# A change to a kernel

A Trainium2 kernel in Tile. Each change is traced through the code before it is run; then its result is given, and at the end why.

## The inputs

From the reference program:

~~~python
D_MODEL = 1024
BATCH = 1
SEQ = 1024
DEPTH = 2
N_MIXERS = 2
SSD_D_INNER = 2 * D_MODEL
SSD_HEAD_DIM = 64
SSD_N_HEADS = SSD_D_INNER // SSD_HEAD_DIM
SSD_N_GROUPS = 4
SSD_HEADS_PER_GROUP = SSD_N_HEADS // SSD_N_GROUPS
SSD_D_STATE = 128
SSD_D_CONV = 4
SSD_CHUNK = 128
SSD_CONV_DIM = SSD_D_INNER + 2 * SSD_N_GROUPS * SSD_D_STATE
SSD_D_IN_PROJ = SSD_D_INNER + SSD_CONV_DIM + SSD_N_HEADS
ATT_HEAD_DIM = 64
ATT_HEADS_PER_GROUP = 8
ATT_PATTERNS = ((128, 1), (512, 4), (2048, 16))
ATT_N_GROUPS = len(ATT_PATTERNS)
ATT_QKV_DIM = ATT_N_GROUPS * 3 * ATT_HEADS_PER_GROUP * ATT_HEAD_DIM
ATT_OUT_DIM = ATT_HEADS_PER_GROUP * ATT_HEAD_DIM
ROPE_THETA = 500000.0
ROPE_DIM = ATT_HEAD_DIM // 4
MOE_N_GROUPS = 4
MOE_EXPERTS_PER_GROUP = 8
MOE_N_EXPERTS = MOE_N_GROUPS * MOE_EXPERTS_PER_GROUP
MOE_TOP_K = 2
MOE_HIDDEN = 512
MOE_BLOCK = 128
DEEPNORM_ALPHA = (2 * DEPTH) ** 0.25
DEEPNORM_BETA = (8 * DEPTH) ** -0.25
LN_EPS = 1e-5
RMS_EPS = 1e-5
NEG_INF = -1e30
~~~

The reference program's inputs, by name, type and shape:

~~~text
x: float32 [1, 1024, 1024]
positions: int32 [1, 1024]
ssd_w_in: float32 [1, 1024, 5152]
ssd_conv_w: float32 [1, 4, 3072]
ssd_conv_b: float32 [1, 3072]
ssd_dt_bias: float32 [1, 32]
ssd_a_log: float32 [1, 32]
ssd_d: float32 [1, 32]
ssd_norm_w: float32 [1, 2048]
ssd_w_out: float32 [1, 2048, 1024]
attn_w_qkv: float32 [1, 1024, 4608]
attn_w_o: float32 [1, 512, 1024]
ln_g: float32 [2, 2, 1024]
ln_b: float32 [2, 2, 1024]
moe_w_router_group: float32 [2, 1024, 4]
moe_b_router_group: float32 [2, 4]
moe_w_router_expert: float32 [2, 1024, 32]
moe_b_router_expert: float32 [2, 32]
moe_w_gate: float32 [2, 32, 1024, 512]
moe_w_up: float32 [2, 32, 1024, 512]
moe_w_down: float32 [2, 32, 512, 1024]
~~~

## The kernel

This version passes the check below. Parts that the changes do not touch are left out, as marked.

~~~python
import math
from contextlib import ExitStack
import numpy as np
import concourse.bass as bass
import concourse.tile as tile
from concourse import mybir
from concourse.masks import make_identity
from concourse._compat import with_exitstack
F32 = mybir.dt.float32
F32R = mybir.dt.float32r
I32 = mybir.dt.int32
BF = mybir.dt.bfloat16
# ... lines 13 to 15 left out
PSUM = bass.MemoryType.PSUM
DRAM = bass.MemoryType.DRAM
P = 128
D = 1024
T = 1024
NT = T // P
KD = D // P
NH = 32
INNER = 2048
CONVD = 3072
ALPHA = 4.0 ** 0.25
EPS = 1e-5
LAG = 1
# ... lines 29 to 34 stand in the diff
    t0, step = run
    return dap(ap, t0 * per * width + base, [[step * per * width, P], [1, width]])
class Pools:
    def __init__(self, rest, **names):
        self.rest, self.names = rest, names
    def tile(self, shape, dtype, name, **kw):
        return self.names.get(name, self.rest).tile(shape, dtype, name=name, **kw)
class Threads:
    def __init__(self):
        self.now, self.live = 0.0, []
    def add(self, gen, rank):
        at = sum(it[3] <= rank for it in self.live)
        self.live.insert(at, [gen, self.now, None, rank])
    def run(self):
        while self.live:
            best = None
            for it in self.live:
                if it[2] is not None and not it[2]():
# ... lines 53 to 57 left out
                if best is None or it[1] < best[1]:
                    best = it
            assert best is not None, "every thread waits"
# ... lines 61 to 71 left out
class Common:
    def __init__(self, nc, pool):
# ... lines 74 to 80 left out
        nc.gpsimd.affine_select(out=self.striu_b, in_=self.ones_b, compare_op=ALU.is_gt, fill=0.0, base=0,
                                pattern=[[1, P]], channel_multiplier=-1)
        self.down = pool.tile([P, 12], F32, name="down")
        nc.gpsimd.iota(self.down[:, 0:4], pattern=[[-1, 4]], base=4, channel_multiplier=0,
                       allow_small_or_imprecise_dtypes=True)
        nc.gpsimd.iota(self.down[:, 4:12], pattern=[[-1, 8]], base=8, channel_multiplier=0,
# ... lines 87 to 89 left out
        self.iotap = pool.tile([P, P], F32, name="iotap")
        nc.gpsimd.iota(self.iotap, pattern=[[1, P]], base=0, channel_multiplier=0,
                       allow_small_or_imprecise_dtypes=True)
        self.iota = self.iotap[:, 0:32]
        self.triu = pool.tile([P, P], F32, name="triu")
        nc.gpsimd.affine_select(out=self.triu, in_=self.ones, compare_op=ALU.is_ge, fill=0.0, base=0,
                                pattern=[[1, P]], channel_multiplier=-1)
def split(nc, hi, lo, src):
    nc.scalar.activation(hi, src, AF.Copy)
    nc.vector.tensor_sub(lo, src, hi.bitcast(F32))
def mm3(nc, out, sh, sl, mh, ml, first, last):
    nc.tensor.matmul(out, lhsT=sh, rhs=mh, start=first, stop=False)
    nc.tensor.matmul(out, lhsT=sh, rhs=ml, start=False, stop=False)
    nc.tensor.matmul(out, lhsT=sl, rhs=mh, start=False, stop=last)
def layer_norm(nc, cm, pool, dst, src, g, b, last=False):
    st = pool.tile([P, 2, 6], F32, name="ln_st", bufs=2)
    for i in range(2):
        nc.vector.bn_stats(st[:, i, :], src[:, i * 512:(i + 1) * 512])
# ... lines 108 to 111 left out
    if last:
        nc.vector.scalar_tensor_tensor(src, src, mv[:, 0:1], g, op0=ALU.subtract, op1=ALU.mult)
        nc.vector.scalar_tensor_tensor(dst, src, mv[:, 3:4], b, op0=ALU.mult, op1=ALU.add)
        return
    nc.vector.scalar_tensor_tensor(mv[:, 2:3], mv[:, 0:1], -1.0, mv[:, 3:4], op0=ALU.mult, op1=ALU.mult)
    nc.scalar.activation(src, src, AF.Identity, scale=mv[:, 3:4], bias=mv[:, 2:3])
    nc.vector.tensor_mul(src, src, g)
    nc.gpsimd.tensor_tensor(dst, src, b, op=ALU.add)
def ssd_phase(tc, cm, x, w_in, conv_w, conv_b, dt_bias, a_log, d_skip, norm_w, w_out, ln_g, ln_b, router):
# ... lines 121 to 125 left out
    with ctx:
        cp = ctx.enter_context(tc.tile_pool(name="a_const", bufs=1, reuse_waits="tile"))
        lp = ctx.enter_context(tc.tile_pool(name="a_late", bufs=2, reuse_waits="tile"))
        ep = ctx.enter_context(tc.tile_pool(name="a_early", bufs=2, reuse_waits="tile"))
        sp = ctx.enter_context(tc.tile_pool(name="a_scan", bufs=2, reuse_waits="tile"))
        sp = Pools(sp, **{n: lp for n in "acc yh yl rs rstd ln_st ln_mv".split()},
                   **{n: ep for n in "BT CT xs zs cv_t cv_v".split()})
        wp = Pools(ep, xth=lp, xtl=lp)
        dr = ctx.enter_context(tc.tile_pool(name="a_dram", bufs=1, space=DRAM))
        ps = ctx.enter_context(tc.tile_pool(name="a_ps", bufs=1, reuse_waits="tile", space=PSUM))
        def pmm(shape, name="mm", bufs=3):
            return ps.tile(shape, F32, name=name, bufs=bufs)
        cw = cp.tile([P, P], F32, name="cw")
        rows = sp.tile([P, P], F32, name="cv_t", bufs=2)
        nc.gpsimd.memset(rows, 0.0)
        nc.sync.dma_start(rows[0:96], conv_w.rearrange("j (t p) -> (j t) p", p=P))
        nc.sync.dma_start(rows[96:120], conv_b.rearrange("(t p) -> t p", p=P))
        pt = pmm([P, 512], "tr", 1)
        nc.tensor.transpose(pt[:, :P], rows, cm.ident)
        nc.scalar.activation(cw, pt[:, :P], AF.Copy, scale=0.5)
# ... lines 146 to 148 left out
        pt = pmm([P, 512], "tr", 1)
        nc.tensor.transpose(pt[:, :16], rows2, cm.ident[:16, :16])
        nc.scalar.activation(nwt, pt[:, :16], AF.Copy)
# ... lines 152 to 162 left out
        lng = cp.tile([P, D], F32, name="lng")
        nc.gpsimd.dma_start(lng, dap(ln_g, 0, [[0, P], [1, D]]))
        lnb = cp.tile([P, D], F32, name="lnb")
        nc.gpsimd.dma_start(lnb, dap(ln_b, 0, [[0, P], [1, D]]))
        wdr = sp.tile([P, KD, NH], F32, name="cv_v", bufs=2)
        nc.sync.dma_start(wdr, w_in[:, 5120:5152].rearrange("(k p) n -> p k n", p=P))
        wdh = cp.tile([P, KD, NH], F32R, name="wdh")
        wdl = cp.tile([P, KD, NH], F32R, name="wdl")
# ... lines 171 to 174 left out
        def prep(h):
            xh = wp.tile([P, KD, 512], F32R, name="xth", bufs=1)
            xl = wp.tile([P, KD, 512], F32R, name="xtl", bufs=1)
            st["x", h] = (xh, xl)
            for c in range(4):
                xt = sp.tile([P, D], F32, name="E", bufs=2)
                nc.sync.dma_start(xt, x[(4 * h + c) * P:(4 * h + c + 1) * P, :])
                for q in range(2):
                    pt = pmm([P, 4, P], "tr", 1)
                    for k in range(4):
                        nc.tensor.transpose(pt[:, k, :], xt[:, (4 * q + k) * P:(4 * q + k + 1) * P], cm.ident)
                    split(nc, xh[:, 4 * q:4 * q + 4, c * P:(c + 1) * P],
                          xl[:, 4 * q:4 * q + 4, c * P:(c + 1) * P], pt)
                    yield 500, 0
        def times(h):
            xh, xl = st["x", h]
            N4 = [P, 4, NH]
            pd = pmm([NH, 512], "sm", 1)
            for k in range(KD):
                mm3(nc, pd, wdh[:, k, :], wdl[:, k, :], xh[:, k, :], xl[:, k, :], k == 0, k == KD - 1)
# ... lines 195 to 200 left out
            def small(name, **kw):
# ... lines 202 to 241 left out
        def load(src):
            wr = wp.tile([P, src.shape[0] // P, src.shape[1]], F32, name="wr", bufs=3)
            nc.sync.dma_start(wr, src.rearrange("(k p) n -> p k n", p=P))
            return wr
        def wsplit(wr):
            wh = wp.tile(list(wr.shape), F32R, name="wh", bufs=2)
            wl = wp.tile(list(wr.shape), F32R, name="wl", bufs=2)
            split(nc, wh, wl, wr)
            return wh, wl
        def scaled(g, ns):
            wr = load(w_out[512 * g:512 * g + 512, ns])
# ... lines 253 to 256 left out
        def ftile(h, w):
            xh, xl = st["x", h]
            wh, wl = w
# ... lines 260 to 291 left out
        def out_unit(h, g, n, w):
            ns = slice(n * 256, (n + 1) * 256)
            wh, wl = w
# ... lines 295 to 305 left out
        def stream():
# ... lines 307 to 321 left out
            def raw(i):
                if i >= len(gemms):
                    return None
                u = gemms[i]
                if u[0] == "out":
                    return scaled(u[2], slice(u[3] * 256, u[3] * 256 + 256))
                c0 = 512 * u[2] + u[3] * P if u[0] == "z" else INNER + u[3] * P
                return load(w_in[:, c0:c0 + P])
            raws = {0: raw(0), 1: raw(1)}
# ... lines 331 to 367 left out
        def scan(h, g, lat):
# ... lines 369 to 379 left out
            S = {}
            def front(c):
                cc = slice(c * P, (c + 1) * P)
# ... lines 383 to 392 left out
                px = pmm([P, 4, P], "tr", 1)
# ... lines 394 to 398 left out
                nc.vector.tensor_tensor(xr, px.rearrange("p f (s q) -> p (f s) q", s=2),
                                        dt[:, c, gh, None].to_broadcast([P, 8, 64]), op=ALU.mult)
# ... lines 401 to 403 left out
                if not (h == 1 and c == 3):
                    xrd = sp.tile([P, 8, 64], F32, name="xrd", bufs=2)
                    nc.gpsimd.tensor_tensor(xrd, xr, dte[:, c, gh, None].to_broadcast([P, 8, 64]), op=ALU.mult)
                for e in range(8):
                    nc.scalar.activation(E[:, e, :], E[:, e, :], AF.Relu, scale=-1.0,
                                         bias=cs[:, c, 8 * g + e:8 * g + e + 1])
                nc.scalar.activation(E, E, AF.Exp, scale=-1.0)
                nc.vector.tensor_tensor(E, E, cb[:, None, :].to_broadcast([P, 8, P]), op=ALU.mult)
                S[c] = E, ecs, zc, xr, xrd
            def middle(c):
                cc = slice(c * P, (c + 1) * P)
                E, ecs, zc, xr, xrd = S[c]
                first = h == 0 and c == 0
                if xrd is not None:
                    pst = pmm([P, 512], "st", 1)
                    nc.tensor.matmul(pst, lhsT=Bt[:, c, :], rhs=xrd, start=True, stop=True)
                if not first:
# ... lines 421 to 428 left out
                if first:
                    nc.vector.tensor_copy(H[g], pst)
                elif xrd is not None:
                    H3 = H[g].rearrange("p (e q) -> p e q", e=8)
                    nc.gpsimd.tensor_tensor(H3, H3, dec[:, c, gh, None].to_broadcast([P, 8, 64]), op=ALU.mult)
                    nc.vector.tensor_tensor(H[g], H[g], pst, op=ALU.add)
                y = sp.tile([P, 4, P], F32, name="y", bufs=2)
                if not first:
# ... lines 437 to 441 left out
                if not first:
# ... lines 443 to 451 left out
                S[c] = yh, yl, sq
            def back(c):
                yh, yl, sq = S.pop(c)
                pr = pmm([P, 1], "sm", 1)
                nc.tensor.matmul(pr, lhsT=sq[:, 0], rhs=onesm[:, 0:1], start=True, stop=True)
                rs = sp.tile([P, 1], F32, name="rs", bufs=2)
                nc.scalar.activation(rs, pr, AF.Copy, bias=4 * EPS)
                rstd = sp.tile([P, 1], F32, name="rstd", bufs=10)
                nc.gpsimd.tensor_tensor(rstd, rs, cm.mhalf, op=ALU.pow)
                Y.append((yh, yl, rstd))
# ... lines 462 to 471 left out
        def done(h, c):
            a = acc[h, c]
            layer_norm(nc, cm, sp, a, a, lng, lnb, h == 1)
            yield 0, 7000
            yield from st["emit"](4 * h + c, a, lambda: sp.tile([P, 4, P], F32, name="yh", bufs=5),
                                  lambda: pmm([P, 4, P], "tr", 1), lambda s: pmm(s, "sm", 1), cp)
        def last_weights():
            wh = wp.tile([P, 4, D], F32R, name="xth", bufs=1)
            wl = wp.tile([P, 4, D], F32R, name="xtl", bufs=1)
            for n in range(4):
                ns = slice(n * 256, (n + 1) * 256)
                split(nc, wh[:, :, ns], wl[:, :, ns], scaled(3, ns))
            return wh, wl
        def last(c, wh, wl):
            yield lambda: len(st["y", 1, 3]) > c and "streamed" in st
            yh, yl, rstd = st["y", 1, 3][c]
            for n in range(2):
                ns = slice(n * 512, (n + 1) * 512)
                po = pmm([P, 512])
                for k in range(4):
                    mm3(nc, po, yh[:, k, :], yl[:, k, :], wh[:, k, ns], wl[:, k, ns], k == 0, k == 3)
# ... lines 493 to 509 left out
class Router:
    def __init__(self, tc, cm, pool, keep, dram, layer, runs, w_rg, b_rg, w_re, b_re):
        nc = tc.nc
        self.tc, self.nc, self.cm, self.pool, self.runs = tc, nc, cm, pool, runs
        wr = pool.tile([P, KD, 36], F32, name=f"rw{layer}")
        nc.sync.dma_start(wr[:, :, 0:4], w_rg.rearrange("(k p) n -> p k n", p=P))
        nc.sync.dma_start(wr[:, :, 4:36], w_re.rearrange("(k p) n -> p k n", p=P))
        self.w = wr
# ... lines 518 to 521 left out
        self.lg = pool.tile([P, NT, 36], F32, name=f"lg{layer}")
        self.gates = keep.tile([P, 2, NT], F32, name=f"gates{layer}")
        self.X = dram.tile([T, D], F32, name=f"X{layer}")
        self.rid = pool.tile([P, NT, 2], F32, name=f"rid{layer}")
        for i, (t0, step) in enumerate(runs):
            nc.gpsimd.iota(self.rid[:, i, :], pattern=[[1, 2]], base=2 * t0 + 1, channel_multiplier=2 * step,
                           allow_small_or_imprecise_dtypes=True)
        self.acc = pool.tile([P, 32], F32, name=f"acc{layer}")
        self.key = pool.tile([P, 2, NT], F32, name=f"key{layer}")
        self.prefix = pool.tile([P, 9, 32], BF, name=f"prefix{layer}")
        nc.gpsimd.memset(self.prefix[:, 0, :], 0.0)
    def tile(self, i, a, half, pt, pl):
        nc = self.nc
        nc.sync.dma_start(token_rows(self.X, self.runs[i], D), a)
        hs = []
        for q in range(2):
            p = pt()
# ... lines 539 to 545 stand in the diff
            hs.append(h)
        yield 900, 1500
        lg = pl([P, 36])
        for k in range(KD):
            nc.tensor.matmul(lg, lhsT=hs[k // 4][:, k % 4, :], rhs=self.w[:, k, :], start=k == 0, stop=k == KD - 1)
        nc.vector.tensor_tensor(self.lg[:, i, :], lg, self.bias, op=ALU.add)
        yield 1700, 6000
    def group(self, i0, n, tmp, half, pp):
        nc, cm = self.nc, self.cm
        V = nc.vector
# ... lines 556 to 561 left out
        def b4(a, m):
            return a[:, :, None].to_broadcast([P, n, m])
        def first(vals, mx, down, m):
            k = t(m)
            V.tensor_tensor(k, vals, b4(mx, m), op=ALU.is_equal)
            V.tensor_tensor(k, k, down[:, None, :].to_broadcast([P, n, m]), op=ALU.mult)
            mk = t()
            V.tensor_reduce(mk, k, axis=AX.X, op=ALU.max)
            V.tensor_tensor(k, k, b4(mk, m), op=ALU.is_equal)
            return k
        gm = t()
        V.tensor_reduce(gm, gl, axis=AX.X, op=ALU.max)
        ohg = first(gl, gm, cm.down[:, 0:4], 4)
        s4 = t(4, 8)
        V.tensor_tensor(s4, el, ohg[:, :, :, None].to_broadcast([P, n, 4, 8]), op=ALU.mult)
# ... lines 577 to 579 left out
        V.tensor_reduce(m1, sel, axis=AX.X, op=ALU.max)
        oh1 = first(sel, m1, cm.down[:, 4:12], 8)
# ... lines 582 to 584 left out
        V.tensor_reduce(m2, sel2, axis=AX.X, op=ALU.max)
        oh2 = first(sel2, m2, cm.down[:, 4:12], 8)
        A = []
        for oh in (oh1, oh2):
            a = t(4, 8)
            V.tensor_tensor(a, ohg[:, :, :, None].to_broadcast([P, n, 4, 8]),
                            oh[:, :, None, :].to_broadcast([P, n, 4, 8]), op=ALU.mult)
            A.append(a.rearrange("p i g e -> p i (g e)"))
        Ab = tmp.tile([P, 4, 32], BF, name="rAb", bufs=1)[:, :n]
        V.tensor_tensor(Ab, A[0], A[1], op=ALU.add)
# ... lines 595 to 600 left out
        oc, R = [], []
        for k in range(2):
# ... lines 603 to 606 left out
            oc.append(half()[:, :n])
            V.tensor_tensor(oc[k], cm.iotap[:, None, :].to_broadcast([P, n, P]), b4(sl, P), op=ALU.is_equal)
            R.append(f)
            V.tensor_tensor(f, A[k], self.rid[:, i0:i0 + n, k, None].to_broadcast([P, n, 32]), op=ALU.mult)
        pi = t(32)
        V.scalar_tensor_tensor(pi, cm.iota[:, None, :].to_broadcast([P, n, 32]), 1024.0, pos, op0=ALU.mult, op1=ALU.add)
        yield 0, 2000
        pr = pp([P, 32])
        for k in range(2):
            for i in range(n):
                nc.tensor.matmul(pr, lhsT=oc[k][:, i, :], rhs=R[k][:, i, :], start=k + i == 0, stop=k == 1 and i == n - 1)
        if i0:
            V.tensor_tensor(self.acc, self.acc, pr, op=ALU.add)
        else:
            V.tensor_copy(self.acc, pr)
        for k in range(2):
            V.tensor_tensor(A[k], A[k], pi, op=ALU.mult)
            V.tensor_reduce(self.key[:, k, i0:i0 + n], A[k], axis=AX.X, op=ALU.add)
        ge = t(4)
        V.tensor_tensor(ge, gl, b4(gm, 4), op=ALU.subtract)
        nc.scalar.activation(ge, ge, AF.Exp)
        gw = t()
        V.tensor_reduce(gw, ge, axis=AX.X, op=ALU.add)
        V.reciprocal(gw, gw)
        ee = t(8)
        V.tensor_tensor(ee, sel, b4(m1, 8), op=ALU.subtract)
        nc.scalar.activation(ee, ee, AF.Exp)
        es = t()
        V.tensor_reduce(es, ee, axis=AX.X, op=ALU.add)
        V.reciprocal(es, es)
        V.tensor_tensor(ee, ee, b4(es, 8), op=ALU.mult)
        pw = []
        for oh in (oh1, oh2):
# ... lines 640 to 642 left out
            pw.append(w)
        sm = t()
        V.tensor_tensor(sm, pw[0], pw[1], op=ALU.add)
        V.reciprocal(sm, sm)
        V.tensor_tensor(sm, sm, gw, op=ALU.mult)
        for k in range(2):
            V.tensor_tensor(self.gates[:, k, i0:i0 + n], pw[k], sm, op=ALU.mult)
    def overflow(self, tmp, pp):
        nc, cm, V = self.nc, self.cm, self.nc.vector
# ... lines 652 to 655 left out
        V.tensor_scalar(gt, cm.iota[0:32, 1:8], 128.0, None, op0=ALU.mult)
        V.tensor_tensor(gt, gt, pc[:, 0:1].to_broadcast([32, 7]), op=ALU.is_lt)
        V.tensor_reduce(ex, gt, axis=AX.X, op=ALU.add)
        pc2 = pp([32, 2])
        nc.tensor.matmul(pc2[:, 0:1], lhsT=cm.triu[0:32, 0:32], rhs=ex, start=True, stop=True)
        M = tmp.tile([32, 33], F32, name="ov_m", bufs=1)
        V.tensor_tensor(M[:, 0:16], cm.iota[0:32, 0:16], pc2[:, 0:1].to_broadcast([32, 16]), op=ALU.is_ge)
        V.tensor_tensor(M[:, 16:32], M[:, 0:16], ex.to_broadcast([32, 16]), op=ALU.mult)
# ... lines 664 to 672 stand in the diff
        V.tensor_scalar(base, base, 128.0, None, op0=ALU.mult)
        return tab, base
    def rows(self, dst, tok, acc, tmp):
        V = self.nc.vector
        V.tensor_scalar(tmp, acc, 0.0, 2.0 * T + 1, op0=ALU.is_equal, op1=ALU.mult)
        V.scalar_tensor_tensor(dst, tmp, -1.0, acc, op0=ALU.add, op1=ALU.add)
        V.tensor_single_scalar(tok, dst, 1, op=ALU.arith_shift_right)
class Moe:
    def __init__(self, tc, cm, rt, layer, w_gate, w_up, w_down, ln_g, ln_b):
        self.tc, self.cm, self.rt, self.layer = tc, cm, rt, layer
        self.w_gate, self.w_up, self.w_down, self.ln_g, self.ln_b = w_gate, w_up, w_down, ln_g, ln_b
        self.scope = ExitStack()
    def run(self, extra=lambda tmp: None):
        tc, cm, rt = self.tc, self.cm, self.rt
        nc = tc.nc
        w_gate, w_up, w_down = self.w_gate, self.w_up, self.w_down
        self.kp = kp = self.scope.enter_context(tc.tile_pool(name=f"m_keep{self.layer}", bufs=1, reuse_waits="tile",
                                                             side="right"))
        dr = self.scope.enter_context(tc.tile_pool(name=f"m_dram{self.layer}", bufs=1, space=DRAM))
        ctx = ExitStack()
        sp = ctx.enter_context(tc.tile_pool(name="m_s", bufs=2, reuse_waits="tile"))
        hp = ctx.enter_context(tc.tile_pool(name="m_h", bufs=3, reuse_waits="tile"))
        wp = ctx.enter_context(tc.tile_pool(name="m_w", bufs=6, reuse_waits="tile"))
# ... lines 696 to 716 stand in the diff
        def gather(g, tok):
# ... lines 718 to 727 stand in the diff
            for q in range(2):
                pt = ps.tile([P, 4, P], F32, name="tr")
# ... lines 730 to 749 stand in the diff
            hh = sp.tile([P, 4, P], F32R, name="hh")
# ... lines 751 to 832 stand in the diff
TWO_PI = 2 * math.pi
def perm_rows(g, j):
    if g == 0:
        return [(0, j * P, 1, P)]
    if g == 1:
        return [(0, (j // 4) * 512 + j % 4, 4, P)]
    return [(0, 2 * j, 16, 64), (64, 2 * j + 1, 16, 64)]
class Rope:
    def __init__(self, tc, pool, tmp, positions):
        nc = tc.nc
        V = nc.vector
        pos = tmp[:, 0:24].bitcast(I32).rearrange("p (g j) -> p g j", g=3)
        nc.sync.dma_start(pos[:, 0, :], dap(positions, 0, [[1, P], [P, NT]]))
        nc.sync.dma_start(pos[:, 1, :], dap(positions, 0, [[4, P], [512, 2], [1, 4]]))
        for r in range(2):
            nc.sync.dma_start(pos[64 * r:64 * r + 64, 2, :], dap(positions, r, [[16, 64], [2, NT]]))
# ... lines 849 to 854 left out
        kk = tmp[:, 256:448].rearrange("p (a b) -> p a b", b=8)
        magic = 1.5 * 2.0 ** 23
        V.tensor_scalar(kk, ang, 1.0 / TWO_PI, magic, op0=ALU.mult, op1=ALU.add)
        V.tensor_scalar(kk, kk, magic, None, op0=ALU.subtract)
# ... lines 859 to 861 left out
        for cc in (c1, c2, c3):
            V.scalar_tensor_tensor(ang, kk, -cc, ang, op0=ALU.mult, op1=ALU.add)
# ... lines 864 to 868 left out
        V.scalar_tensor_tensor(kk, ang, -1.0, ang, op0=ALU.mult, op1=ALU.min)
        V.tensor_scalar(kk, kk, math.pi / 2, None, op0=ALU.add)
        nc.scalar.activation(self.cos, kk, AF.Sin)
        self.mask = mask = pool.tile([P, 2 * P], F32, name="mask")
        nc.gpsimd.memset(mask, 0.0)
        nc.gpsimd.affine_select(out=mask[:, 0:P], in_=mask[:, 0:P], compare_op=ALU.is_ge, fill=-1e30, base=0,
                                pattern=[[1, P]], channel_multiplier=-1)
        nc.gpsimd.affine_select(out=mask[:, P:], in_=mask[:, P:], compare_op=ALU.is_ge, fill=-1e30, base=0,
# ... lines 877 to 880 left out
def attn_phase(tc, cm, rope_, xd, before, w_qkv, w_o, ln_g, ln_b, runs, emit):
    nc = tc.nc
    w_qkv, w_o = w_qkv[0], w_o[0]
    V = nc.vector
    cosb, sinb, mask, mask2 = rope_.cos, rope_.sin, rope_.mask, rope_.mask2
    ctx = ExitStack()
    with ctx:
        wp = ctx.enter_context(tc.tile_pool(name="c_w", bufs=2, reuse_waits="tile"))
        xp = ctx.enter_context(tc.tile_pool(name="c_x", bufs=2, reuse_waits="tile"))
        dr = ctx.enter_context(tc.tile_pool(name="c_dram", bufs=1, space=DRAM))
        ps = ctx.enter_context(tc.tile_pool(name="c_ps", bufs=1, reuse_waits="tile", space=PSUM))
        sp = Pools(None, **{n: wp for n in "xt qk u1 u2 qt".split()}, **{n: xp for n in "xh xl kt".split()})
        late = {}
        def pmm(shape, name="mm", bufs=2):
            return ps.tile(shape, F32, name=name, bufs=bufs)
        def open_late():
            before.scope.close()
            cp = ctx.enter_context(tc.tile_pool(name="c_const", bufs=1, reuse_waits="tile", side="right"))
            sp.rest = ctx.enter_context(tc.tile_pool(name="c_late", bufs=2, reuse_waits="tile", side="right"))
            sp.names["mt"] = cp
            lng = cp.tile([P, D], F32, name="lng")
            nc.sync.dma_start(lng, dap(ln_g, 0, [[0, P], [1, D]]))
            lnb = cp.tile([P, D], F32, name="lnb")
            nc.sync.dma_start(lnb, dap(ln_b, 0, [[0, P], [1, D]]))
            late["ln"], late["tmp"] = (lng, lnb), cp
        od = dr.tile([2, T, 512], F32, name="od")
        mld = dr.tile([2, T, 16], F32, name="mld")
        def load(src):
            wr = wp.tile([P, src.shape[0] // P, src.shape[1]], F32, name="wr", bufs=2)
            nc.sync.dma_start(wr, src.rearrange("(k p) n -> p k n", p=P))
            return wr
        def weights(src):
            wr = load(src)
            wh = wp.tile(list(wr.shape), F32R, name="wh", bufs=2)
            wl = wp.tile(list(wr.shape), F32R, name="wl", bufs=2)
            split(nc, wh, wl, wr)
            return wh, wl
        KT, VT, QT, XS = {}, {}, {}, {}
# ... lines 919 to 921 left out
        def prep(g, j, xt=None):
            if xt is None:
                xt = sp.tile([P, D], F32, name="xt", bufs=4)
                for p0, t0, step, n in perm_rows(g, j):
                    nc.sync.dma_start(xt[p0:p0 + n, :], dap(xd, t0 * D, [[step * D, n], [1, D]]))
            xh = sp.tile([P, KD, P], F32R, name="xh", bufs=4)
            xl = sp.tile([P, KD, P], F32R, name="xl", bufs=4)
            for q in range(2):
                pt = pmm([P, 4, P], "tr", 2)
                for k in range(4):
                    nc.tensor.transpose(pt[:, k, :], xt[:, (4 * q + k) * P:(4 * q + k + 1) * P], cm.ident)
                split(nc, xh[:, 4 * q:4 * q + 4, :], xl[:, 4 * q:4 * q + 4, :], pt)
            XS[g, j] = xh, xl
        def rope(g, j, pq):
            r = sp.tile([P, 4, 64], F32, name="qk", bufs=3)
            nc.scalar.activation(r, pq.rearrange("p (a b) -> p a b", a=4), AF.Copy)
# ... lines 938 to 940 left out
            V.tensor_tensor(u1, r4, cosb[:, 8 * g + j, None, None, :].to_broadcast([P, 4, 2, 8]), op=ALU.mult)
            for z in range(2):
                V.tensor_tensor(u2[:, :, z, :], r4[:, :, 1 - z, :],
                                sinb[:, 8 * g + j, z, None, :].to_broadcast([P, 4, 8]), op=ALU.mult)
            V.tensor_tensor(r4, u1, u2, op=ALU.add)
            return r
        def flip(dst, n, r):
            pt = pmm([P, 2, P], "tr", 2)
            for i in range(2):
                nc.tensor.transpose(pt[:, i, :], r[:, 2 * i:2 * i + 2, :].rearrange("p a b -> p (a b)"), cm.ident)
            V.tensor_copy(dst[:, 2 * n:2 * n + 2, :], pt)
        def stream():
            pieces = [(i, s, n) for i in range(6) for s in (1, 0, 2) for n in range(2)]
            def piece(k):
                if k < len(pieces):
                    i, s, n = pieces[k]
                    c0 = (3 * steps[i][0] + s) * 512 + n * 256
# ... lines 958 to 968 stand in the diff
                wh, wl = nxt
                nxt = piece(k + 1)
                for c in range(4):
                    j = 4 * h + c
                    xh, xl = XS[g, j]
# ... lines 974 to 979 stand in the diff
                        nc.scalar.activation(VT[g, j][:, n * 256:(n + 1) * 256], pq, AF.Copy)
                    else:
                        dst = KT if s == 1 else QT
                        if n == 0:
                            dst[g, j] = sp.tile([P, 4, P], F32, name="kt" if s == 1 else "qt", bufs=8 if s == 1 else 5)
                        pend.append((dst[g, j], n, rope(g, j, pq)))
                    while len(pend) > (LAG if s != 2 else 0):
                        flip(*pend.pop(0))
                    if s == 2 and n == 1 and i < 5:
                        g2, h2 = steps[i + 1]
                        for cc in {1: (0,), 2: (1,), 3: (2, 3)}.get(c, ()):
                            prep(g2, 4 * h2 + cc)
# ... lines 992 to 994 left out
            for n in range(2):
                w = nxt
                nxt = piece(len(pieces) + 1) if n == 0 else None
# ... lines 998 to 1003 left out
            wo = [weights(w_o[:, n * 512:(n + 1) * 512]) for n in range(2)]
            for c in range(4, 8):
                threads.add(tail(c, wo), 0)
        def out(i, n, wh, wl):
            ns = slice(n * 512, (n + 1) * 512)
            po = pmm([P, 512])
            m = M[i]
            for k in range(4):
                mm3(nc, po, m[:, k, :], m[:, 4 + k, :], wh[:, k, :], wl[:, k, :], k == 0, k == 3)
            if n == 0:
                A[i] = sp.tile([P, D], F32, name="xt", bufs=4)
                nc.sync.dma_start(A[i], token_rows(xd, runs[i], D))
            V.scalar_tensor_tensor(A[i][:, ns], A[i][:, ns], ALPHA, po, op0=ALU.mult, op1=ALU.add)
        def finish(i):
            layer_norm(nc, cm, sp, A[i], A[i], *late["ln"], i > 3)
            yield 0, 7000
            yield from emit(i, A[i], lambda: sp.tile([P, 4, P], F32, name="s", bufs=4),
                            lambda: pmm([P, 4, P], "tr", 2), lambda s: pmm(s, "mm", 2), late["tmp"])
# ... lines 1022 to 1027 left out
        def attend(i):
# ... lines 1029 to 1036 left out
            def scores(u):
# ... lines 1038 to 1051 left out
                pS = pmm([P, 2, nk], "S", 3)
                a = slice(64 * z, 64 * z + 64)
# ... lines 1054 to 1058 left out
                for m in range(2):
                    hd = 4 * hq + 2 * m + z
                    V.tensor_tensor_reduce(out=s_[:, m, :], in0=pS[:, m, :], in1=msk, scale=1.0, scalar=-3e38,
                                           op0=ALU.add, op1=ALU.max, accum_out=ml[:, hd:hd + 1])
                    V.tensor_scalar(nm[:, hd:hd + 1], ml[:, hd:hd + 1], -0.125, None, op0=ALU.mult)
                    nc.scalar.activation(s_[:, m, :], s_[:, m, :], AF.Exp, scale=0.125,
# ... lines 1065 to 1067 left out
            def turn(u):
                c, hq, z = u
                s_ = soft.pop(u)
                nk = s_.shape[-1]
                pt = pmm([P, 2, nk], "tr", 2)
# ... lines 1073 to 1076 left out
                if z:
                    nc.scalar.activation(pT, pt, AF.Copy)
# ... lines 1079 to 1081 left out
            def values(u):
                c, hq, z = u
                j, blocks = info(c)
                pT = pTs.pop(u)
# ... lines 1086 to 1094 left out
                if hq == 1 and z == 1:
                    o = sp.tile([P, 512], F32, name="o", bufs=2)
                    nc.scalar.activation(o, pv, AF.Copy)
# ... lines 1098 to 1114 left out
        def merge(i):
            ob, mlb, o, ml = O0.pop(i)
# ... lines 1117 to 1120 left out
            V.tensor_tensor(e[:, 0:2], mlb[:, :, 0:8], mx[:, None, :].to_broadcast([P, 2, 8]), op=ALU.subtract)
            V.tensor_tensor(e[:, 2], ml[:, 0:8], mx, op=ALU.subtract)
            nc.scalar.activation(e, e, AF.Exp, scale=0.125)
# ... lines 1124 to 1128 left out
            V.tensor_tensor(e, e, mx[:, None, :].to_broadcast([P, 3, 8]), op=ALU.mult)
            o3 = o.rearrange("p (h d) -> p h d", d=64)
            nc.gpsimd.tensor_tensor(o3, o3, e[:, 2, :, None].to_broadcast([P, 8, 64]), op=ALU.mult)
            o4 = ob.rearrange("p g (h d) -> p (g h) d", d=64)
            V.tensor_tensor(o4, o4, e[:, 0:2].rearrange("p g h -> p (g h)")[:, :, None].to_broadcast([P, 16, 64]),
# ... lines 1134 to 1137 left out
            pt = pmm([P, 4, P], "tr", 2)
            for k in range(4):
                nc.tensor.transpose(pt[:, k, :], ob[:, 0, k * P:(k + 1) * P], cm.ident)
            m = sp.tile([P, KD, P], F32R, name="mt", bufs=4)
# ... lines 1142 to 1151 left out
def route(rt):
    def emit(i, a, half, pt, pl, tmp):
        yield from rt.tile(i, a, half, pt, pl)
        rt.seen.add(i)
        if i in GROUPS:
            i0, n = GROUPS[i]
            yield lambda: all(k in rt.seen for k in range(i0 + n))
            yield from rt.group(*GROUPS[i], tmp, half, pl)
    return emit
@with_exitstack
def kernel_body(ctx, tc, x, positions, ssd_w_in, ssd_conv_w, ssd_conv_b, ssd_dt_bias, ssd_a_log, ssd_d,
# ... lines 1163 to 1166 left out
    cp = ctx.enter_context(tc.tile_pool(name="common", bufs=1))
    first = ExitStack()
    rp = first.enter_context(tc.tile_pool(name="router0", bufs=1))
    dr = ctx.enter_context(tc.tile_pool(name="scratch", bufs=1, space=DRAM))
    cm = Common(nc, cp)
    x2 = dr.tile([T, D], F32, name="x2")
    runs = ([(i * P, 1) for i in range(NT)], [(512 * (i // 4) + i % 4, 4) for i in range(NT)])
    rt = []
    def router(layer, pool):
        rt.append(Router(tc, cm, pool, cp, dr, layer, runs[layer], moe_w_router_group[layer], moe_b_router_group[layer],
                         moe_w_router_expert[layer], moe_b_router_expert[layer]))
        return route(rt[layer])
    def moe(layer):
        return Moe(tc, cm, rt[layer], layer, moe_w_gate[layer], moe_w_up[layer], moe_w_down[layer], ln_g[layer, 1],
                   ln_b[layer, 1])
    ssd_phase(tc, cm, x, ssd_w_in, ssd_conv_w, ssd_conv_b, ssd_dt_bias, ssd_a_log, ssd_d, ssd_norm_w, ssd_w_out,
              ln_g[0, 0], ln_b[0, 0], lambda: router(0, rp))
    sp = ctx.enter_context(tc.tile_pool(name="second", bufs=1, reuse_waits="tile", side="right"))
    made = []
    m = moe(0)
    m.run(lambda tmp: made.extend([Rope(tc, sp, tmp, positions), router(1, sp)]))
    first.close()
    attn_phase(tc, cm, made[0], x2, m, attn_w_qkv, attn_w_o, ln_g[1, 0], ln_b[1, 0], runs[1], made[1])
# ... lines 1190 to 1196 stand in the diff
        'moe_w_router_expert', 'moe_b_router_expert', 'moe_w_gate', 'moe_w_up', 'moe_w_down']
_OUTS = [((1, 1024, 1024), 'float32')]
def kernel(**inputs):
    import concourse.bacc as _bacc
    import concourse.tile as _tile
    from concourse import mybir as _mybir
    from concourse.bass_utils import run_bass_kernel_spmd as _run
    nc = _bacc.Bacc("TRN2", target_bir_lowering=False, num_devices=1)
    arrays, args = {}, []
    for name in _INS:
        a = np.ascontiguousarray(inputs[name])
        arrays[f"in_{name}_dram"] = a
        args.append(nc.dram_tensor(f"in_{name}_dram", a.shape, _mybir.dt.from_np(a.dtype), kind="ExternalInput").ap())
    for i, (shape, dtype) in enumerate(_OUTS):
        dt = _mybir.dt.from_np(np.dtype(dtype))
        args.append(nc.dram_tensor(f"out_{i}_dram", shape, dt, kind="ExternalOutput").ap())
# ... lines 1213 to 1216 left out
~~~

## The check

Each version is built for the chip and then run in the instruction-level simulator with its race detector on. The run must end, and the outputs must be finite and agree with the reference within bounds. A version can fail by a data race, a semaphore race, a deadlock, NaN or inf, wrong values, a read of memory that it has not written, or a refusal by the build. The simulator fills memory that was never written with NaN and refuses most reads of bytes that still belong to an earlier tile. Tile gives a tile its slot at its first write; tiles of one tag take their slots in the order in which the code first writes them, while other ready work may be reordered; a deadlock over slots is found when the kernel is built.

## Change 1, to the kernel above

~~~diff
--- before.py
+++ after.py
@@ -29,6 +29,7 @@
 ATT_LAT = 1000
 SCAN_LAT = 4500
 LAST_LAT = 2500
+OVER = 8
 def dap(ap, off, dims):
     return bass.AP(tensor=ap.tensor, offset=ap.offset + off, ap=[list(d) for d in dims])
 def token_rows(ap, run, width, per=1, base=0):
@@ -539,7 +540,7 @@
             for k in range(4):
                 nc.tensor.transpose(p[:, k, :], a[:, (4 * q + k) * P:(4 * q + k + 1) * P], self.cm.ident)
             h = half()
-            if q:
+            if q or i > 3:
                 nc.scalar.activation(h, p, AF.Copy)
             else:
                 nc.vector.tensor_copy(h, p)
@@ -664,9 +665,10 @@
         V.tensor_copy(M[:, 32:33], ex)
         pr = pp([P, 33])
         nc.tensor.matmul(pr, lhsT=cm.ones[0:32, :], rhs=M, start=True, stop=True)
-        tab = self.pool.tile([P, 33], I32, name="ov_tab")
+        tab = self.pool.tile([P, 34], I32, name="ov_tab")
         V.tensor_scalar(tab[:, 0:16], pr[:, 0:16], 31.0, None, op0=ALU.min)
         V.tensor_copy(tab[:, 32:33], pr[:, 32:33])
+        V.tensor_scalar(tab[:, 33:34], pr[:, 32:33], 1.0, 0.0, op0=ALU.subtract, op1=ALU.max)
         base = self.pool.tile([P, 16], F32, name="ov_base")
         V.scalar_tensor_tensor(base, pr[:, 16:32], -1.0, cm.iota[:, 1:17], op0=ALU.mult, op1=ALU.add)
         V.scalar_tensor_tensor(base, pr[:, 0:16], 8.0, base, op0=ALU.mult, op1=ALU.add)
@@ -696,21 +698,23 @@
         ps = ctx.enter_context(tc.tile_pool(name="m_ps", bufs=2, reuse_waits="tile", space=PSUM))
         self.Y = Y = dr.tile([2 * T, D], F32, name="Y")
         G = [sp.tile([P, D], F32, name=f"G{i}", bufs=1) for i in range(2)]
-        self.lng = kp.tile([P, D], F32, name="lng", bufs=1)
-        self.lnb = kp.tile([P, D], F32, name="lnb", bufs=1)
         self.yt = lambda: kp.tile([P, D], F32, name="yt", bufs=3)
-        n_pre = [0]
-        def pre(m=4):
-            n_pre[0] += 1
-            return kp.tile([P, 2048], F32, name=f"pre{n_pre[0] % m}", bufs=1)
-        def raw(src, ahead=False):
-            wr = pre(2) if ahead else wp.tile([P, 2048], F32, name="wr")
-            nc.sync.dma_start(wr.rearrange("p (k n) -> p k n", n=src.shape[-1]), src)
+        spare = [0]
+        def raw(src, small=False, **kw):
+            if small:
+                n = ("yt", "lng", "yt", "lnb", "yt")[spare[0] % 5]
+                wr = kp.tile([P, 1024], F32, name=n, bufs=3 if n == "yt" else 1)
+                spare[0] += 1
+            else:
+                wr = wp.tile([P, 2048], F32, name="wr")
+            if kw:
+                nc.gpsimd.memset(wr, 0.0)
+            nc.sync.dma_start(wr.rearrange("p (k n) -> p k n", n=src.shape[-1]), src, **kw)
             return wr
         def weights(src, wr, to=None):
             if isinstance(wr, tuple):
                 return wr
-            wh, wl = to or [hp.tile([P, 2048], F32R, name=n) for n in ("wh", "wl")]
+            wh, wl = to or [hp.tile(list(wr.shape), F32R, name=n) for n in ("wh", "wl")]
             split(nc, wh, wl, wr)
             n = src.shape[-1]
             return wh.rearrange("p (k n) -> p k n", n=n), wl.rearrange("p (k n) -> p k n", n=n)
@@ -718,10 +722,12 @@
             nc.gpsimd.indirect_dma_start(out=g, out_offset=None, in_=rt.X[:, :],
                                          in_offset=bass.IndirectOffsetOnAxis(ap=tok, axis=0),
                                          bounds_check=T - 1, oob_is_err=False)
-        def parts(wg, wu, wd):
-            up = [w.rearrange("(p k) n -> p k n", k=KD)[:, 4 * q:4 * q + 4, :] for w in (wg, wu) for q in range(2)]
-            return up + [wd.rearrange("(k p) n -> p k n", p=P)[:, 2 * q:2 * q + 2, :] for q in range(2)]
-        def up(g, srcs, raws):
+        def parts(wg, wu, wd, m=4):
+            up = [w.rearrange("(p k) n -> p k n", k=KD)[:, q:q + m, :] for w in (wg, wu) for q in range(0, KD, m)]
+            m //= 2
+            down = [wd.rearrange("(k p) n -> p k n", p=P)[:, q:q + m, :] for q in range(0, 4, m)]
+            return list(zip(up, [None] * len(up))), list(zip(down, [None] * len(down)))
+        def up(g, pieces):
             g = g.rearrange("t (p k) -> t k p", k=KD)
             xh = sp.tile([P, KD, P], F32R, name="xh")
             xl = sp.tile([P, KD, P], F32R, name="xl")
@@ -730,20 +736,19 @@
                 for k in range(4):
                     nc.tensor.transpose(pt[:, k, :], g[:, 4 * q + k, :], cm.ident)
                 split(nc, xh[:, 4 * q:4 * q + 4, :], xl[:, 4 * q:4 * q + 4, :], pt)
-            pg = []
-            for i in range(2):
-                p = ps.tile([P, 512], F32, name="gu")
-                for q in range(2):
-                    wh, wl = weights(srcs[2 * i + q], raws[2 * i + q])
-                    for k in range(4):
-                        kk = 4 * q + k
-                        mm3(nc, p, xh[:, kk, :], xl[:, kk, :], wh[:, k, :], wl[:, k, :], kk == 0, kk == 7)
-                pg.append(p)
+            pg = [ps.tile([P, 512], F32, name="gu") for _ in range(2)]
+            n = 0
+            for src, wr in pieces:
+                wh, wl = weights(src, wr)
+                for k in range(src.shape[1]):
+                    i, kk = divmod(n, KD)
+                    mm3(nc, pg[i], xh[:, kk, :], xl[:, kk, :], wh[:, k, :], wl[:, k, :], kk == 0, kk == KD - 1)
+                    n += 1
             h = sp.tile([P, 512], F32, name="h")
             nc.scalar.activation(h, pg[0], AF.Silu)
             nc.vector.tensor_mul(h, h, pg[1])
             return h
-        def down(h, srcs, raws, row):
+        def down(h, pieces, row):
             pt = ps.tile([P, 4, P], F32, name="tr")
             for k in range(4):
                 nc.tensor.transpose(pt[:, k, :], h[:, k * P:(k + 1) * P], cm.ident)
@@ -751,82 +756,112 @@
             hl = sp.tile([P, 4, P], F32R, name="hl")
             split(nc, hh, hl, pt)
             p = [ps.tile([P, 512], F32, name="dn") for _ in range(2)]
-            for q in range(2):
-                wh, wl = weights(srcs[q], raws[q])
-                for k in range(2):
-                    kk = 2 * q + k
+            kk = 0
+            for src, wr in pieces:
+                wh, wl = weights(src, wr)
+                for k in range(src.shape[1]):
                     for n in range(2):
                         ns = slice(512 * n, 512 * n + 512)
                         mm3(nc, p[n], hh[:, kk, :], hl[:, kk, :], wh[:, k, ns], wl[:, k, ns], kk == 0, kk == 3)
+                    kk += 1
             y = sp.tile([P, D], F32, name="y")
             nc.scalar.activation(y[:, 0:512], p[0], AF.Copy)
             nc.vector.tensor_copy(y[:, 512:1024], p[1])
             return nc.gpsimd.indirect_dma_start(out=Y[:, :], out_offset=bass.IndirectOffsetOnAxis(ap=row, axis=0),
                                                 in_=y, in_offset=None, bounds_check=2 * T - 1, oob_is_err=False)
         for g in G:
-            nc.vector.memset(g, 0.0)
-        S, R, hs = {}, {}, {}
-        S[0] = parts(w_gate[0], w_up[0], w_down[0])
-        R[0] = [raw(s) for s in S[0]]
+            nc.gpsimd.memset(g, 0.0)
+        def load(pieces, *slots, **kw):
+            for i in slots:
+                pieces[i] = (pieces[i][0], raw(pieces[i][0], **kw))
+        def place(v, names=("ov_row", "ov_tok")):
+            key = sp.tile([P, 2 * NT], F32, name="ov_key", bufs=1)
+            nc.vector.tensor_tensor(key, rt.key.rearrange("p k i -> p (k i)"), base[:, v].to_broadcast([P, 2 * NT]),
+                                    op=ALU.subtract)
+            pr = ps.tile([P, 1], F32, name="tr")
+            for j in range(0, 2 * NT, 4):
+                oc = sp.tile([P, 4, P], F32, name="h")
+                nc.vector.tensor_tensor(oc, cm.iotap[:, None, :].to_broadcast([P, 4, P]),
+                                        key[:, j:j + 4, None].to_broadcast([P, 4, P]), op=ALU.is_equal)
+                for i in range(j, j + 4):
+                    k, t = divmod(i, NT)
+                    nc.tensor.matmul(pr, lhsT=oc[:, i - j, :], rhs=rt.rid[:, t, k:k + 1], start=i == 0,
+                                     stop=i == 2 * NT - 1)
+            row, tok = [sp.tile([P, 1], I32, name=n, bufs=1) for n in names]
+            rt.rows(row, tok, pr, sp.tile([P, 1], F32, name="ov_f", bufs=1))
+            return row, tok
+        def of_expert(e):
+            return [w[bass.ds(e, 1)].rearrange("o a b -> (o a) b") for w in (w_gate, w_up, w_down)]
+        U, W, hs = {}, {}, {}
+        U[0], W[0] = parts(w_gate[0], w_up[0], w_down[0])
+        U[1], W[1] = parts(w_gate[1], w_up[1], w_down[1])
+        load(U[0], 0, 1, 2, 3)
+        load(W[0], 0, 1)
+        for i in range(2):
+            U[0][i] = (U[0][i][0], weights(*U[0][i], [kp.tile([P, 2048], F32R, name=f"pre{2 * i + z}") for z in range(2)]))
+        load(U[1], 0, 1)
         tab, base = rt.overflow(sp, lambda s: ps.tile(s, F32, name="tr"))
         rows = sp.tile([P, 32], I32, name="rows", bufs=1)
         toks = sp.tile([P, 32], I32, name="toks", bufs=1)
         rt.rows(rows, toks, rt.acc, sp.tile([P, 32], F32, name="rows_f", bufs=1))
         gather(G[0], toks[:, 0:1])
-        W0 = weights(S[0][0], R[0][0], [kp.tile([P, 2048], F32R, name=f"pre{i}", bufs=1) for i in (2, 3)])
-        n_over = nc.values_load(tab[0:1, 32:33], min_val=0, max_val=16)
-        with tc.For_i(0, n_over, 1) as v:
-            e = nc.sync.value_load(tab[0:1, bass.ds(v, 1)], min_val=0, max_val=31)
-            key = sp.tile([P, 2 * NT], F32, name="ov_key", bufs=1)
-            nc.vector.tensor_tensor(key, rt.key.rearrange("p k i -> p (k i)"),
-                                    base[:, bass.ds(v, 1)].to_broadcast([P, 2 * NT]), op=ALU.subtract)
-            pr = ps.tile([P, 1], F32, name="tr")
-            for k in range(2):
-                for i in range(NT):
-                    oc = sp.tile([P, P], F32, name="h")
-                    j = k * NT + i
-                    nc.vector.tensor_tensor(oc, cm.iotap, key[:, j:j + 1].to_broadcast([P, P]), op=ALU.is_equal)
-                    nc.tensor.matmul(pr, lhsT=oc, rhs=rt.rid[:, i, k:k + 1], start=j == 0, stop=j == 2 * NT - 1)
-            row = sp.tile([P, 1], I32, name="row", bufs=1)
-            tok = sp.tile([P, 1], I32, name="tok", bufs=1)
-            rt.rows(row, tok, pr, sp.tile([P, 1], F32, name="row_f", bufs=1))
+        n_rest = nc.values_load(tab[0:1, 33:34], min_val=0, max_val=15)
+        with tc.For_i(0, n_rest, 1) as v:
+            e = nc.sync.value_load(tab[0:1, bass.ds(v + 1, 1)], min_val=0, max_val=31)
+            row, tok = place(bass.ds(v + 1, 1))
             gather(G[1], tok)
-            srcs = parts(*[w[bass.ds(e, 1)].rearrange("o a b -> (o a) b") for w in (w_gate, w_up, w_down)])
-            raws = [raw(s, True) for s in srcs]
-            down(up(G[1], srcs[:4], raws[:4]), srcs[4:], raws[4:], row)
+            u, w = parts(*of_expert(e), m=2)
+            load(u, *range(len(u)), small=True)
+            load(w, *range(len(w)), small=True)
+            down(up(G[1], u), w, row)
+        n_over = nc.sync.value_load(tab[0:1, 32:33], min_val=0, max_val=16)
+        e_over = nc.sync.value_load(tab[0:1, 0:1], min_val=0, max_val=31)
+        order = [*range(OVER), 32, *range(OVER, 32)]
+        spots = {e: (rows[:, e:e + 1], toks[:, e:e + 1]) for e in range(32)}
+        kw = {e: {} for e in range(32)}
+        kw[32] = dict(cond=n_over > 0)
+        U[32], W[32] = parts(*of_expert(e_over))
         self.xa = {}
-        for e in range(33):
-            if e < 32:
-                if e:
-                    gather(G[e % 2], toks[:, e:e + 1])
-                    S[e] = parts(w_gate[e], w_up[e], w_down[e])
-                    R[e] = [raw(s) for s in S[e][:4]]
-                else:
-                    R[0][0] = W0
-                hs[e] = up(G[e % 2], S[e][:4], R[e][:4])
-            if e == 2:
+        for n in range(34):
+            if n == 2:
+                spots[32] = place(slice(0, 1), ("row1", "tok1"))
+            if n < 33:
+                e = order[n]
+                if n:
+                    gather(G[n % 2], spots[e][1])
+                    if e not in U:
+                        U[e], W[e] = parts(w_gate[e], w_up[e], w_down[e])
+                    load(U[e], *[i for i in range(4) if U[e][i][1] is None], **kw[e])
+                hs[e] = up(G[n % 2], U[e])
+            if n == 2:
+                self.lng, self.lnb = [kp.tile([P, D], F32, name=n) for n in ("lng", "lnb")]
                 nc.sync.dma_start(self.lng, dap(self.ln_g, 0, [[0, P], [1, D]]))
                 nc.sync.dma_start(self.lnb, dap(self.ln_b, 0, [[0, P], [1, D]]))
-            if e == 4:
+            if n == 4:
                 extra(sp.tile([P, D], F32, name="y"))
-            if 8 <= e < 24 and e % 2 == 0:
-                i = (e - 8) // 2
+            if 8 <= n < 24 and n % 2 == 0:
+                i = (n - 8) // 2
                 if i % 2 == 0:
-                    t = pre().rearrange("p (i d) -> p i d", i=2)
+                    t = kp.tile([P, 2, D], F32, name=f"pre{i // 2}")
                     self.xa[i], self.xa[i + 1] = t[:, 0], t[:, 1]
                 nc.sync.dma_start(self.xa[i], token_rows(rt.X, rt.runs[i], D))
                 nc.scalar.activation(self.xa[i], self.xa[i], AF.Copy, scale=ALPHA)
-            if e:
-                if e > 1:
-                    R[e - 1] += [raw(s) for s in S[e - 1][4:]]
-                down(hs.pop(e - 1), S[e - 1][4:], R.pop(e - 1)[4:], rows[:, e - 1:e])
+            if n:
+                e = order[n - 1]
+                load(W[e], *[i for i in range(2) if W[e][i][1] is None], **kw[e])
+                down(hs.pop(e), W[e], spots[e][0])
         ctx.close()
-    def combine(self, i, store):
+    def combine(self, i, store, first=False):
         nc, rt, a = self.tc.nc, self.rt, self.xa[i]
         for k in range(2):
             y = self.yt()
+            gate = rt.gates[:, k, i:i + 1]
             nc.sync.dma_start(y, token_rows(self.Y, rt.runs[i], D, 2, k * D))
-            nc.vector.scalar_tensor_tensor(a, y, rt.gates[:, k, i:i + 1], a, op0=ALU.mult, op1=ALU.add)
+            if k or first:
+                nc.vector.scalar_tensor_tensor(a, y, gate, a, op0=ALU.mult, op1=ALU.add)
+            else:
+                nc.scalar.activation(y, y, AF.Copy, scale=gate)
+                nc.gpsimd.tensor_tensor(a, a, y, op=ALU.add)
         layer_norm(nc, self.cm, self.kp, a, a, self.lng, self.lnb, True)
         nc.sync.dma_start(token_rows(store, rt.runs[i], D), a)
         return a
@@ -958,11 +993,8 @@
                     return weights(w_qkv[:, c0:c0 + 256])
                 return weights(w_o[:, (k - len(pieces)) * 512:(k - len(pieces) + 1) * 512])
             nxt = piece(0)
-            for c in range(NT):
-                a = before.combine(c, xd)
-                if c < 4:
-                    prep(0, c, a)
-            open_late()
+            for c in range(4):
+                prep(0, c, before.combine(c, xd, c < 2))
             pend = []
             for k, (i, s, n) in enumerate(pieces):
                 g, h = steps[i]
@@ -974,6 +1006,10 @@
                     pq = pmm([P, 256])
                     for kk in range(KD):
                         mm3(nc, pq, xh[:, kk, :], xl[:, kk, :], wh[:, kk, :], wl[:, kk, :], kk == 0, kk == KD - 1)
+                    if k == 1:
+                        before.combine(4 + c, xd)
+                        if c == 3:
+                            open_late()
                     if s == 2:
                         if n == 0:
                             VT[g, j] = sp.tile([P, 512], F32, name="vt", bufs=8)
@@ -1190,7 +1226,7 @@
     m = moe(1)
     m.run()
     for i in range(NT):
-        m.combine(i, out[0])
+        m.combine(i, out[0], i == 0)
     m.scope.close()
 _INS = ['x', 'positions', 'ssd_w_in', 'ssd_conv_w', 'ssd_conv_b', 'ssd_dt_bias', 'ssd_a_log', 'ssd_d', 'ssd_norm_w',
         'ssd_w_out', 'attn_w_qkv', 'attn_w_o', 'ln_g', 'ln_b', 'moe_w_router_group', 'moe_b_router_group',
~~~

### Trace

1. Hunks in order.
- `OVER = 8`: new constant.
- `Router.tile`: the q=0 copy moves to ScalarE for i>3.
- `overflow`: `tab` grows to [P,34]; column 33 = max(count−1,0).
- `raw`: the `pre()` ring goes; small pieces use kp tags yt/lng/lnb; memset plus `cond` DMA.
- `parts/up/down`: lists of (src, raw) pairs, piece size m.
- `run`: G memset on GpSimd, `place`, preloads, loop over n_rest, pseudo-expert 32, lng/lnb allocated at n==2, xa in `pre{i//2}`.
- `combine`: ScalarE plus GpSimd form for k=0.
- attention: combines 4..7 and `open_late` move into piece k==1.
- final combine gets the `first` flag.

2. Router copy. `activation(h, p, AF.Copy)` reads PSUM and writes SBUF, and ScalarE may do both. Closed.

3. `tab[:, 33:34]` is written from `pr[:, 32:33]` by VectorE with one PSUM input. Count 0 gives max(−1,0)=0; count 16 gives 15, inside `max_val=15`. The loop reads column v+1 ≤ 15 in `tab[:, 0:16]` and `base[:, 0:16]`. Slot 0 goes to pseudo-expert 32, so all slots are covered once.

4. `parts`. With m=4: up has q=0,4 for two matrices, 4 pieces of [P,4,512]=2048 words; down has m=2, q=0,2, [P,2,1024]=2048. With m=2: 8 up pieces [P,2,512]=1024 and 4 down pieces [P,1,1024]=1024, matching the [P,1024] small tile. In `up`, n runs 0..15; `divmod(n, KD)` gives pg[0] for 0..7 and pg[1] for 8..15, with start at kk 0 and stop at kk 7. In `down`, kk ends at 3 in both forms. Shapes agree.

5. Small ring in the loop: 12 loads, tags yt,lng,yt,lnb,yt,yt,lng,yt,lnb,yt,yt,lng. yt has 3 slots, so piece 5 waits for `split` of piece 0. Does that split depend on a later sync DMA? It needs a wh/wl slot (3), freed by matmuls that need xh from the GpSimd gather, and the gather needs only `place`. Down pieces wait on splits of up pieces, which come earlier in consumption order. No cycle. lng/lnb as constants are first written at n==2, after the loop, so no live tile of those tags crosses it.

6. What is live across the loop? `wr` has 6 slots. `load(U[0],0..3)` takes 4 and `load(W[0],0,1)` takes 2. Splitting U[0][0..1] into pre0..pre3 frees two, and `load(U[1], 0, 1)` takes them. The loop uses `small=True` and no `wr`. It also uses tags xh, xl, h, hh, hl, y, wh, wl, tr, gu, dn; none has a tile live from outside, since the `overflow` PSUM tiles are consumed into tab/base before it. G[0] is gathered before and untouched inside. Closed.

7. `wr` after the loop. At n=0, `up` skips the splits for tuples and frees U0[2],U0[3]. At n=1, `load` fills only `None` entries, U1[2],U1[3]; live are W0×2, U1×4 = 6. `up(1)` frees four and `down(0)` frees W0. At n=2, U2 takes 4, then W1 takes 2, which makes 6. W1 is consumed by `down(1)`, after `up(2)`. The count never needs a seventh slot ahead of its consumer. At n=33 only `load(W[31])` and `down` run.

8. `place` at n==2. `oc` takes tag "h" with [P,4,P] = 2048 bytes, the same size as `h`, and the pool has bufs=2. At that point hs[1] is live in one slot until `down` at the end of n=2; hs[0] was released by the transposes in `down` of n=1. The four `oc` tiles pass one by one through the free slot: oc2 waits for the four matmuls on oc1, which precede `up(2)` on TensorE. Then hs[2] takes that slot. `down(1)` comes later and does not gate `oc`. `pr` holds one "tr" slot through 16 matmuls, start at i==0 and stop at 15; live tiles do not share a bank. `divmod(i, NT)` matches the `p (k i)` key order and `rid[:, t, k]`. row1/tok1 are separate tags from ov_row/ov_tok. Closed.

9. Pseudo-expert 32 with n_over=0. The gather at n=8 goes into G[0]. Is anything unwritten read? The memset writes `wr` to 0 before the `cond` DMA, so a skipped load leaves zeros. What does `place` match? With total 0, M[:,0]=(0≥0)=1 for all 32 experts, so pr0=32, tab0=min(32,31)=31, and base=(8·32−0+1)·128=32896. Keys are at most 31·1024+1023=32767, so no match occurs. `rows` then gives dst=2049−1=2048 > 2047 and tok=1024 > 1023, and both are dropped under `oob_is_err=False`. G[0] keeps expert 6's finite rows, y is zero and never stored. With n_over>0 the DMA overwrites the memset, a write-after-write on one tile that Tile tracks. How the builder signals completion for a skipped conditional DMA is not printed, and the Trainium skill does not say.

10. `order` parity. G[n%2] is indexed by n in both gather and `up`; `down` uses `order[n-1]` with `spots[e][0]`. At n=9, e=32 uses row1 and W[32] with the cond. At n=10, `down` handles expert 8. Consistent.

11. pre tags. pre0/pre1 hold U0[0] hi/lo, pre2/pre3 hold U0[1], each 8192 bytes and released after `up(0)`. xa uses [P,2,D] = 8192 bytes at n=8,12,16,20. The weights call omits `bufs=1`, but the pool `kp` has `bufs=1`. The comprehension name `n` for lng/lnb is local to it. kp holds yt 12 KiB, lng/lnb 8 KiB and pre 32 KiB as before; growth is a few small tags.

12. `combine`. ScalarE scales y by the [P,1] pointer `gate`; GpSimd adds two SBUF tiles, with no PSUM operand. The sum a + g0·y0 + g1·y1 is unchanged. The GpSimd write of `a` is followed by VectorE reads, tracked on the tile.

13. Attention move. pieces[0]=(0,1,0) and pieces[1]=(0,1,1), both K projections. What do they allocate before `open_late`? `rope` uses qk/u1/u2, `flip` writes kt, and all are named in `sp`, so `sp.rest` being None is not touched. "vt" first comes at k=4. At k==1, c=3, `combine(7)` precedes `before.scope.close()`. xa[0..3] were read by `prep` before the close. x2 rows 4..7 are stored at k=1 and first read by `prep(g2, …)` at k=5, traced later on the DRAM tile x2. Lines 992–994 and the start condition of `attend` are left out; within the printed lines QT for step 0 appears only at k=2, after the pools open.

14. Weighing. No slot cycle, unwritten read or illegal operand appears in the printed lines. The riskiest new access is the conditional load into `wr` for pseudo-expert 32, closed for data by `nc.gpsimd.memset(wr, 0.0)` and for stores by `bounds_check=2 * T - 1`. The next risks are the full six-slot `wr` ring and the "h" tag shared with a live hs[1], both of which trace without a cycle. A builder refusal of `cond`, or a race report around it, remains possible but is not shown. The forecast is a pass.

Verdict before the run: it passes the check (chance of passing: 66 in 100).

### Result

The version passed the check.

## Why change 1 passed

A near version deadlocked:

~~~text
DeadlockException: Deadlock detected!
Tile h_9272 (needed by I-9273, InstTensorTensor from kernel.py::782) is waiting for a slot of tag 'h' (without tag= or offset=, a tile's tag is its name) of pool 'm_s' (bufs=2); all of that tag's slots are held by h_9121, h_9266.
Tile wh_9404 (needed by I-9406, InstActivation from kernel.py::99) is waiting for a slot of tag 'wh' (without tag= or offset=, a tile's tag is its name) of pool 'm_h' (bufs=3); all of that tag's slots are held by wh_9321, wh_9337, wh_9388.
[cut]
~~~

From that version to this one:

~~~diff
--- before.py
+++ after.py
@@ -708,4 +708,6 @@
             else:
                 wr = wp.tile([P, 2048], F32, name="wr")
+            if kw:
+                nc.gpsimd.memset(wr, 0.0)
             nc.sync.dma_start(wr.rearrange("p (k n) -> p k n", n=src.shape[-1]), src, **kw)
             return wr
@@ -822,4 +824,6 @@
         self.xa = {}
         for n in range(34):
+            if n == 2:
+                spots[32] = place(slice(0, 1), ("row1", "tok1"))
             if n < 33:
                 e = order[n]
@@ -831,5 +835,4 @@
                 hs[e] = up(G[n % 2], U[e])
             if n == 2:
-                spots[32] = place(slice(0, 1), ("row1", "tok1"))
                 self.lng, self.lnb = [kp.tile([P, D], F32, name=n) for n in ("lng", "lnb")]
                 nc.sync.dma_start(self.lng, dap(self.ln_g, 0, [[0, P], [1, D]]))
~~~

The tightest spot is tag "h" in pool `m_s`, which has `bufs=2` and now serves both the expert result `h` and the `oc` tiles of `place`. The rule is the check's own: tiles of one tag are first written in code order, so a tile needs a slot freed by code that does not itself wait for that tile's first write.

In the near version `place` stood after `hs[e] = up(G[n % 2], U[e])` at n==2. Both slots were then held by hs[1] and hs[2], the last two tiles of the tag written before `place`; the message names them h_9121 and h_9266. The first `oc`, h_9272, written by an InstTensorTensor, waited for a slot. hs[1] is freed only by the transposes in `down`, which the code places after `place`. The message is cut, but the code closes the cycle: those transposes write a tile of tag "tr" that follows `pr` in code order, and the first write of `pr` is a matmul that needs the first `oc`. The wait on tag 'wh' is likely a consequence. The build found the deadlock, so no program resulted.

This version runs `spots[32] = place(slice(0, 1), ("row1", "tok1"))` at the top of n==2. hs[0] was released by `down` at n=1 and only hs[1] is live. The four `oc` tiles pass in turn through the free slot, each freed by its four matmuls, and hs[2] follows. Inside the `For_i` body `place` also precedes `up`. The other difference, the memset of `wr` before the `cond` load, does not touch tag "h". Behaviour of the `cond` load on a chip is not run.

The trace in hindsight. Step 8 decided it: one "h" slot is free when `place` runs. Step 13's "QT for step 0 appears only at k=2" holds for its first appearance: with `s in (1, 0, 2)` and `n in range(2)`, it is allocated at k=2, after `open_late` at k=1. Step 9 left the conditional DMA open and step 13 rested on left-out lines around `attend`; the pass settles both for the builder and simulator on these inputs, though it does not show whether the skipped load with n_over=0 occurred.

To carry over. When a change adds scratch tiles under a tag that also carries a result from one loop trip to the next, count the live tiles of that tag against `bufs` at the exact line of the new first write. At least one slot must be freed by code that does not itself wait for that write, through data or through the code order of another tag.
